# Two-layer modulated transformer block with pooled, neighbourhood, latent attention and feed-forward

A Trainium2 kernel in Tile, and a series of changes to it. Each change is traced through the code, then its result is given.

A prelude normalises six 128-row token tiles (`x_prep`), transposes them on the tensor engine into `xnt` (`x_turn`), and forms the first modulation vectors block by block (`ada_mm`, `column`). `mod(b)` scales and shifts feature block b of `xnt` into a high part `hhi` and a low part `hlo`, and `u_mm(b)` multiplies that block by two prepared weights `w0` into PSUM. Many matmuls carry precision by splitting operands into F32R pairs and summing three products. Two layers then run the pool, attention and feed-forward branches as Python generators, whose issue order `Sched` chooses from a time model. Tile derives all semaphores from the tile accesses and hands out pool slots by tag, so a read is ordered behind the writes that stand before it in the code.

## The inputs

The reference program's inputs, by name, type and shape:

~~~text
x: float32 [1, 512, 1024]
c: float32 [1, 1024]
ctx: float32 [1, 256, 1024]
c_ctx: float32 [1024]
w_ada: float32 [2, 1024, 6144]
b_ada: float32 [2, 6144]
norm_pre1: float32 [2, 1024]
norm_post1: float32 [2, 1024]
norm_pre2: float32 [2, 1024]
norm_post2: float32 [2, 1024]
w_in: float32 [2, 1024, 5920]
na_rpb: float32 [2, 8, 15, 31]
pool_w: float32 [2, 4, 128, 128]
pool_scale: float32 [2, 512]
mla_q_norm: float32 [2, 512]
w_uq: float32 [2, 512, 768]
mla_kv_norm: float32 [2, 256]
w_ukv: float32 [2, 256, 1024]
w_branch: float32 [2, 3, 512, 1024]
w_o: float32 [2, 1024, 1024]
w_up: float32 [2, 1024, 5632]
conv_w: float32 [2, 3, 5632]
conv_b: float32 [2, 5632]
w_down: float32 [2, 2816, 1024]
~~~

## The kernel

This version passes the check below. Parts that the changes do not touch are left out, as marked.

~~~python
import math
from contextlib import ExitStack
import concourse.bass as bass
import concourse.tile as tile
from concourse import mybir
from concourse.masks import make_identity
F32 = mybir.dt.float32
F32R = mybir.dt.float32r
AF = mybir.ActivationFunctionType
ALU = mybir.AluOpType
AX = mybir.AxisListType
PSUM = bass.MemoryType.PSUM
DRAM = bass.MemoryType.DRAM
D = 1024
KD = 8
SX = 512
SC = 256
NL = 2
EPS = 1e-6
FF = 2816
NFT = FF // 128
NEG = -1.0e30
HP = 100
BC = 704
PACE0, PACE1 = 12000.0, 6000.0
POOL_NORM = ()
KGAP = 800.0
T_PRI, S_PRI, K_PRI = 2, 0, 1
DRATE = 360.0
APOOL = (7, 9, 11, 13)
NF, XDVE = 3, (1, 3, 5)
START = [(0, 0), (1, 0), (0, 1), (1, 1), (1, 2), (1, 3), (1, 4), (1, 5), (0, 2), (2, 0), (0, 3), (2, 1), (0, 4)]
ATT_SCALE = 96 ** -0.5
W_Q, W_K, W_V, W_U, W_CQ, W_CKV, W_KR, W_G = 0, 4, 8, 12, 16, 20, 22, 23
NWIN = 47
BIAS_OF_BLOCK = (0, 1, 1, 2)
BAND0 = (0, 8, 24, 32)
class Need:
    def __init__(self, reads=(), takes=(), at=0.0):
        self.reads, self.takes, self.at = reads, takes, at
class Sched:
    HOP = 230.0
    SLACK = 1500.0
    def __init__(self):
        self.t = 0.0
        self.ready, self.last, self.slots, self.slot_of = {}, {}, {}, {}
        self.busy = {}
        self.npool, self.by = 0, {}
        self.back, self.end = None, 0.0
    def pool(self, pool, bufs):
        return _Pool(self, pool, bufs)
    def took(self, key, bufs, name):
        sl = self.slots.setdefault(key, [])
        war = 0.0
        if len(sl) >= bufs:
            old = min(sl, key=lambda x: self.last.get(x, 0.0))
            sl.remove(old)
            war = self.last.get(old, 0.0)
        sl.append(name)
        self.ready[name] = self.last[name] = war
    def free_at(self, key, bufs):
        sl = self.slots.get(key, [])
        return 0.0 if len(sl) < bufs else min(self.last.get(x, 0.0) for x in sl) + self.HOP
    def put(self, eng, start, dur):
        q = self.busy.setdefault(eng, [])
        while len(q) > 40:
            q.pop(0)
        lo = q[0][0] if q else 0.0
        start = max(start, lo)
        for n, (a, b) in enumerate(q):
            if start + dur <= a:
                q.insert(n, (start, start + dur))
                return start + dur
            start = max(start, b)
        q.append((start, start + dur))
        return start + dur
    def op(self, eng, dur, outs, ins, late=0.0):
# ... lines 78 to 100 left out
    def when(self, w):
        t = w.at
        for x in w.reads:
            t = max(t, self.ready.get(x.name, 0.0) + self.HOP + self.SLACK)
        for p, tag, bufs in w.takes:
            t = max(t, p.free_at(tag, bufs))
        return t
    def step(self, u):
        w = next(u[3])
        u[2] = w if callable(w) or isinstance(w, Need) else self.t + w
    def run(self, gens):
        live = [[p, n, 0.0, g] for n, (p, g) in enumerate(gens)]
        while live:
            best = None
            for u in live + ([self.back] if self.back else []):
                w = u[2]
                if callable(w):
                    if not w():
                        continue
                    w = u[2] = self.t
                if isinstance(w, Need):
# ... lines 122 to 134 left out
    def background(self, g):
        self.flush()
        self.back = [-1, 0, self.t, g]
    def flush(self):
        while self.back:
            try:
                next(self.back[3])
            except StopIteration:
                self.back = None
class _Pool:
    def __init__(self, sch, pool, bufs):
        self.sch, self.pool, self.bufs = sch, pool, bufs
        sch.npool += 1
        self.id = sch.npool
    def tile(self, shape, dt, tag=None, bufs=None, name=None):
        kw = {} if bufs is None else {"bufs": bufs}
        t = self.pool.tile(shape, dt, tag=tag or name, name=name, **kw)
        self.sch.took((self.id, tag or name), bufs or self.bufs, t.name)
        return t
    def free_at(self, tag, bufs):
        return self.sch.free_at((self.id, tag), bufs or self.bufs)
class _Eng:
    BASE = {"V": (69.0, 1.042), "A": (93.0, 0.834), "P": (146.0, 2.107)}
    def __init__(self, sch, key, eng):
        self.sch, self.key, self.eng = sch, key, eng
    def __getattr__(self, op):
        f = getattr(self.eng, op)
        def call(*a, **kw):
            r = f(*a, **kw)
            outs, ins, n, psum, ptr = [], [], 0, False, 0
            for k, v in list(enumerate(a)) + list(kw.items()):
                if hasattr(v, "shape") and hasattr(v, "name"):
                    (outs if k in ("out", "accum_out", 0) else ins).append(v.name)
                    m = 1
                    for d in v.shape[1:]:
# ... lines 170 to 187 left out
    def __init__(self, sch, nc):
        self.vector = _Eng(sch, "V", nc.vector)
        self.scalar = _Eng(sch, "A", nc.scalar)
        self.gpsimd = _Eng(sch, "P", nc.gpsimd)
        self.sync = _Eng(sch, "D", nc.sync)
        self.tensor = nc.tensor
def body(tc, I, out):
# ... lines 195 to 197 left out
    def mm(out, lhsT, rhs, start, stop):
        n = 1
        for d in rhs.shape[1:]:
            n *= d
        sch.pe(max(n, 256) * 0.4167 + 2.5 if rhs.dtype == F32R else max(n, 16) * 1.667, out.name, [lhsT.name, rhs.name])
        nc.tensor.matmul(out=out, lhsT=lhsT, rhs=rhs, start=start, stop=stop)
    def tr(out, in_):
        sch.pe(109, out.name, [in_.name])
        nc.tensor.transpose(out=out, in_=in_, identity=ident)
    const = es.enter_context(tc.tile_pool(name="const", bufs=1))
    dram = es.enter_context(tc.tile_pool(name="dram", bufs=1, space=DRAM))
    wp = sch.pool(es.enter_context(tc.tile_pool(name="wp", bufs=1)), 1)
    sm = es.enter_context(tc.tile_pool(name="sm", bufs=8))
    ad = es.enter_context(tc.tile_pool(name="ad", bufs=1))
    psum = {}
    pes = [ExitStack()]
    def psum_pools(name, nmm, n1):
        pes[0].close()
        pes[0] = ExitStack()
        psum["mm"] = sch.pool(pes[0].enter_context(tc.tile_pool(name="mm" + name, bufs=nmm, space=PSUM, reuse_waits="tile")), nmm)
        if n1:
            psum["p1"] = sch.pool(pes[0].enter_context(tc.tile_pool(name="p1" + name, bufs=n1, space=PSUM, reuse_waits="tile")), n1)
    class _P:
        def __init__(self, k):
            self.k = k
        def tile(self, *a, **kw):
            return psum[self.k].tile(*a, **kw)
        def free_at(self, tag, bufs):
            return psum[self.k].free_at(tag, bufs)
# ... lines 227 to 231 left out
    ident = const.tile([128, 128], F32, name="ident")
    make_identity(tc.nc, ident)
    ones = const.tile([128, 128], F32, name="ones")
    nc.vector.memset(ones, 1.0)
    sel = const.tile([128, 4], F32, name="sel")
# ... lines 237 to 239 left out
    mhalf = const.tile([128, 8], F32, name="mhalf")
    nc.vector.memset(mhalf, -0.5)
    rope_c = const.tile([128, 768], F32, name="rope_c")
    xs = [dram.tile([SX, D], F32, name=f"xs{i}") for i in range(3)]
    cs = [dram.tile([SC, D], F32, name=f"cs{i}") for i in range(2)]
    moda = [dram.tile([2, 6 * D], F32, name=f"moda{i}") for i in range(NL)]
    accd = [dram.tile([8, 128, 768], F32, name=f"accd{i}") for i in range(NL)]
    gated = [dram.tile([8, 128, 768], F32, name=f"gated{i}") for i in range(NL)]
    cnt = {"lo": 0}
    def split(src, n, hi, lo, eng=None, scale=None):
        if scale is not None:
            nc.scalar.activation(out=hi, in_=src, func=AF.Copy, scale=scale)
            nc.vector.scalar_tensor_tensor(out=lo, in0=src, scalar=scale, in1=hi.bitcast(F32),
                                           op0=ALU.mult, op1=ALU.subtract)
            return
        nc.scalar.copy(out=hi, in_=src)
        cnt["lo"] += 1
        e = eng or (nc.gpsimd if cnt["lo"] % 3 == 0 else nc.vector)
        e.tensor_sub(out=lo, in0=src, in1=hi.bitcast(F32))
    class W:
        def __init__(self, src, shape, scale=None):
            self.src, self.shape, self.scale = src, shape, scale
            self.raw = self.w = None
            self.n = 1
            for s_ in shape:
                self.n *= s_
        def dma(self):
            if self.raw is None:
                self.raw = wp.tile([128, 1024], F32, tag="raw", bufs=3, name="raw")
                nc.sync.dma_start(out=self.raw[:, :self.n], in_=self.src)
        def prep(self, pool=wp):
            if self.w is None:
                self.dma()
                n = self.n
                hi = pool.tile([128, 1024], F32R, tag="whl", bufs=4, name="whi")
                lo = pool.tile([128, 1024], F32R, tag="whl", bufs=4, name="wlo")
                split(self.raw[:, :n], n, hi[:, :n], lo[:, :n], scale=self.scale)
                if len(self.shape) == 2:
                    r = lambda t: t[:, :n].rearrange("p (k c) -> p k c", k=self.shape[0])
                else:
                    r = lambda t: t[:, :n].rearrange("p (a k c) -> p a k c", a=self.shape[0], k=self.shape[1])
                self.w, self.whi, self.wlo = (r(hi), r(lo)), hi, lo
            return self.w
    def dense(tasks):
        ws = []
        for w, _ in tasks:
            if w is not None and w not in ws:
                ws.append(w)
        pos = {id(w): n for n, w in enumerate(ws)}
        def ahead(n):
            for m in range(n, min(n + 2, len(ws))):
                ws[m].dma()
            if n < len(ws):
                ws[n].prep()
        ahead(0)
        seen = set()
        for w, g in tasks:
            if w is not None:
                w.prep()
                if id(w) not in seen:
                    seen.add(id(w))
                    ahead(pos[id(w)] + 1)
                yield Need([w.whi, w.wlo], [MM])
            yield from g(w.w if w is not None else None)
    def parts(T):
        return [(0, SX), (SX, T)] if T > SX else [(0, T)]
    def mm3(ps, w, mov, nk, T):
        (wh, wl), (mh, ml) = w, mov
        n = 0
        for k in range(nk):
# ... lines 310 to 313 left out
            if k < nk - 1:
                yield 0
    def evac(ps, hi, lo, scale=None):
        if scale is None:
            nc.scalar.copy(out=hi, in_=ps)
            nc.vector.tensor_sub(out=lo, in0=ps, in1=hi.bitcast(F32))
        else:
            nc.scalar.activation(out=hi, in_=ps, func=AF.Copy if isinstance(scale, float) else AF.Identity, scale=scale)
            nc.vector.scalar_tensor_tensor(out=lo, in0=ps, scalar=scale, in1=hi.bitcast(F32),
                                           op0=ALU.mult, op1=ALU.subtract)
    def rstd_of(ss, ss2=None):
        r = sm.tile([128, 1], F32, tag="rstd", name="rstd")
        nc.gpsimd.tensor_scalar(out=r, in0=ss, scalar1=1.0 if ss2 is None else ss2, scalar2=D * EPS,
                                op0=ALU.mult if ss2 is None else ALU.add, op1=ALU.add)
        nc.gpsimd.tensor_tensor(out=r, in0=r, in1=mhalf[:, 0:1], op=ALU.pow)
        return r
    st = const.tile([128, 8, 2], F32, name="st")
    tch = sm.tile([128, 16], F32, tag="tch", bufs=2, name="tch")
    cin = sm.tile([128, 16], F32, tag="cin", bufs=1, name="cin")
    nc.sync.dma_start(out=cin, in_=I["c2"])
    nc.scalar.activation(out=tch, in_=cin, func=AF.Tanh, scale=0.5)
    nc.vector.scalar_tensor_tensor(out=tch, in0=tch, scalar=1.0, in1=cin, op0=ALU.add, op1=ALU.mult)
    nc.vector.tensor_scalar_mul(out=st.rearrange("p k s -> p (k s)"), in0=tch, scalar1=0.5)
    def ada_end(l, ch, ps, ns):
        sec, half = ch // 2, ch % 2
        gain = {1: "norm_pre1", 2: "norm_post1", 4: "norm_pre2", 5: "norm_post2"}.get(sec)
        cols = slice(ch * 512, (ch + 1) * 512)
        bt = ad.tile([2, 512], F32, tag="adab", bufs=1, name="adab")
        nc.sync.dma_start(out=bt, in_=I["b_ada2"][l, :, cols])
        rt = ad.tile([2, 512], F32, tag="adar", bufs=1, name="adar")
        nc.vector.tensor_add(out=rt, in0=ps[0:2, :], in1=bt)
        if gain is not None:
            gt = ad.tile([2, 512], F32, tag="adag", bufs=1, name="adag")
# ... lines 347 to 351 left out
    def ada_raw(l, ch, q):
        raw = wp.tile([128, 1024], F32, tag="raw", bufs=3, name="rawa")
        nc.sync.dma_start(out=raw, in_=I["w_ada"][l, ch, q])
        return raw
    def ada_back(items, pace):
        for l, ch, ns in items:
            accs = [ad.tile([128, 512], F32, tag="adacc", bufs=2, name="adacc") for _ in range(ns)]
            for q in range(4):
                raw = ada_raw(l, ch, q)
                yield Need([raw])
                for k in (2 * q, 2 * q + 1):
                    w = raw[:, (k % 2) * 512:(k % 2 + 1) * 512]
                    for s in range(ns):
                        sc = st[:, k, s:s + 1]
                        if k == 0:
                            nc.vector.tensor_scalar_mul(out=accs[s], in0=w, scalar1=sc)
                        else:
                            nc.vector.scalar_tensor_tensor(out=accs[s], in0=w, scalar=sc, in1=accs[s],
                                                           op0=ALU.mult, op1=ALU.add)
                yield pace
            yield Need(accs, [P1])
            ps = ps1.tile([128, 512], F32, tag="p1", name="adaps")
            for s in range(ns):
                mm(out=ps[0:2, :], lhsT=sel[:, 2 * s:2 * s + 2], rhs=accs[s], start=s == 0, stop=s == ns - 1)
            ada_end(l, ch, ps, ns)
    def load_mod(l, sec, s, pool, tag):
        t = pool.tile([128, D], F32, tag=tag, name="modt")
        nc.sync.dma_start(out=t, in_=moda[l][s:s + 1, sec * D:(sec + 1) * D].to_broadcast([128, D]))
        return t
    def norm_to_h(xt, A, B, pool, hhi, hlo, tt, late=False):
        ss = sm.tile([128, 1], F32, tag="ss", name="ss")
        t = pool.tile([128, D], F32, tag="ht", bufs=2, name="ht")
# ... lines 384 to 390 left out
        for g in range(2):
            yield Need([t], [P1])
            ps = ps1.tile([128, 512], F32, tag="p1", name="hps")
# ... lines 394 to 397 left out
    def softmax_tail(P, n, s):
        r = sm.tile([128, 1], F32, tag="rs", name="rs")
        nc.vector.reciprocal(out=r, in_=s)
        nc.vector.tensor_scalar_mul(out=P[:, :n], in0=P[:, :n], scalar1=r)
    def transpose_n(P, n):
        ps = ps1.tile([128, 512], F32, tag="p1", name="tps")
        for i in range(n):
            tr(ps[:, i * 128:(i + 1) * 128], P[:, i * 128:(i + 1) * 128])
        return ps
    def first2(w0, w1, mov, T, dst):
        ws = (w0.prep(), w1.prep())
        for _ in ws:
            dst.append(pmm.tile([128, 1024], F32, tag="mm", name="f2ps"))
# ... lines 411 to 425 left out
    def token_chain(g, tt):
        yield from g
        tokens[tt] = sch.end
    SIDES = ("left", "right")
    hes = ExitStack()
    hp = hes.enter_context(tc.tile_pool(name="hp0", bufs=1, side="left", reuse_waits="tile"))
    hhi = hp.tile([128, KD, 768], F32R, tag="hhi", name="hhi")
    hlo = hp.tile([128, KD, 768], F32R, tag="hlo", name="hlo")
    f2 = []
    with tc.tile_pool(name="pre0", bufs=1, side="right", reuse_waits="tile") as pre:
        pre = sch.pool(pre, 1)
        sel34 = pre.tile([34, 2], F32, name="sel34")
        nc.vector.memset(sel34, 0.0)
        nc.vector.tensor_copy(out=sel34[0:2], in_=ident[0:2, 0:2])
        nc.vector.tensor_copy(out=sel34[32:34], in_=ident[32:34, 32:34])
        st34 = pre.tile([128, 8, 34], F32R, name="st34")
        nc.gpsimd.memset(st34.bitcast(F32), 0.0)
        nc.vector.tensor_copy(out=st34[:, :, 0:2], in_=st)
        nc.vector.tensor_sub(out=st34[:, :, 32:34], in0=st, in1=st34[:, :, 0:2].bitcast(F32))
        adac = pre.tile([128, 3, 8], F32, name="adac")
        nc.sync.dma_start(out=adac, in_=I["ada_c"])
        nc.vector.tensor_scalar(out=adac[:, 0], in0=adac[:, 0], scalar1=32.0, scalar2=None, op0=ALU.mult)
        nc.vector.tensor_scalar(out=adac[:, 1], in0=adac[:, 1], scalar1=1.0, scalar2=None, op0=ALU.add)
        NRAW = 5
        xnt = pre.tile([128, KD, 768], F32, tag="xnt", name="xnt")
        raws, xin = {}, {}
        def raw_load(n):
            if n < 16:
                raws[n] = pre.tile([128, 1024], F32, tag="raw0", bufs=NRAW, name="raw0")
                nc.sync.dma_start(out=raws[n], in_=I["w_ada0"][n // 2, n % 2])
        def x_load(i):
            xin[i] = pre.tile([128, D], F32, tag="xt", bufs=6, name="xt")
            src, r = (I["x"], i) if i < 4 else (I["ctx"], i - 4)
            nc.sync.dma_start(out=xin[i], in_=src[r * 128:(r + 1) * 128, :])
        w0 = [W(I["w_in"][0, W_U + 3 - n], (8, 128)) for n in range(2)]
        for f, n in START:
            (raw_load, x_load, lambda n: w0[n].dma())[f](n)
        ahl, evs, col = {}, {}, {}
        def x_prep(i):
            xt = xin[i]
            ss = sm.tile([128, 1], F32, tag="ss", name="ss")
            sq = pre.tile([128, D], F32, tag="sq", name="sq")
            nc.scalar.activation(out=sq, in_=xt, func=AF.Square, accum_out=ss)
            r = rstd_of(ss)
            nc.vector.tensor_scalar_mul(out=xt, in0=xt, scalar1=r)
        def x_turn(i):
            ps = pmm.tile([128, 1024], F32, tag="mm", name="xps")
            for k in range(KD):
                tr(ps[:, k * 128:(k + 1) * 128], xin[i][:, k * 128:(k + 1) * 128])
            (nc.vector.tensor_copy if i in XDVE else nc.scalar.copy)(out=xnt[:, :, i * 128:(i + 1) * 128],
                                                                     in_=ps.rearrange("p (k c) -> p k c", k=KD))
        def ada_split(n):
            if 2 * NF <= n < 16:
                hi = pre.tile([128, 1024], F32R, tag="ahl", bufs=6, name="ahi")
                lo = pre.tile([128, 1024], F32R, tag="ahl", bufs=6, name="alo")
                nc.scalar.copy(out=hi, in_=raws[n])
                (nc.gpsimd if n in APOOL else nc.vector).tensor_sub(out=lo, in0=raws[n], in1=hi.bitcast(F32))
                raw_load(n + NRAW)
                ahl[n] = hi, lo
        def ada_mm(n):
            if n >= 16:
                return
            b, q = n // 2, n % 2
            if q == 0:
                evs[b] = [ps1.tile([128, 512], F32, tag="p1", name="adaps")]
            ps = evs[b][0]
            for kk in range(4):
                k = 4 * q + kk
                if b < NF:
                    mm(out=ps[0:2, 0:256], lhsT=st[:, k, :], rhs=raws[n][:, kk * 256:(kk + 1) * 256], start=k == 0, stop=k == 7)
                    continue
                for x, w in enumerate(ahl[n]):
                    mm(out=ps[0:34, 0:256], lhsT=st34[:, k, :], rhs=w[:, kk * 256:(kk + 1) * 256],
                       start=k + x == 0, stop=k + x == 8)
            if b < NF:
                raw_load(n + NRAW)
            if q:
                rows = 2 if b < NF else 34
                ev = pre.tile([34, 256], F32, tag="ev", bufs=2, name="ev")
                nc.vector.tensor_copy(out=ev[0:rows], in_=ps[0:rows, 0:256])
                evs[b].append(ev[0:rows])
        def column(b):
            if b >= KD:
                return
            ps, ev = evs[b]
            for z in range(2):
                mm(out=ps[:, 256 + 2 * z:258 + 2 * z], lhsT=ev[:, z * 128:(z + 1) * 128], rhs=sel34[0:ev.shape[0]], start=True, stop=True)
            ab = pre.tile([128, 4], F32, tag="ab", bufs=4, name="ab")
            nc.vector.tensor_scalar(out=ab[:, 0:2], in0=ps[:, 256:258], scalar1=adac[:, 1, b:b + 1],
                                    scalar2=adac[:, 0, b:b + 1], op0=ALU.add, op1=ALU.mult)
            nc.vector.tensor_scalar(out=ab[:, 2:4], in0=ps[:, 258:260], scalar1=adac[:, 2, b:b + 1], scalar2=None, op0=ALU.add)
            col[b] = ab
        def mod(b):
            if b >= KD:
                return
            ab = col[b]
            for s in range(2):
                c = slice(0, SX) if s == 0 else slice(SX, 768)
                A, B = ab[:, s:s + 1], ab[:, 2 + s:3 + s]
                nc.scalar.activation(out=hhi[:, b, c], in_=xnt[:, b, c], func=AF.Identity, scale=A, bias=B)
                nc.vector.tensor_scalar(out=xnt[:, b, c], in0=xnt[:, b, c], scalar1=A, scalar2=B, op0=ALU.mult, op1=ALU.add)
                nc.vector.tensor_sub(out=hlo[:, b, c], in0=xnt[:, b, c], in1=hhi[:, b, c].bitcast(F32))
        def u_mm(b):
            if b == 0:
                f2.extend(pmm.tile([128, 1024], F32, tag="mm", name="f2ps") for _ in range(2))
            for c in (slice(0, SX), slice(SX, 768)):
                for q in range(2):
                    wh, wl = w0[q].prep()
                    for n, (ww, mv) in enumerate(((wh, hhi), (wl, hhi), (wh, hlo))):
                        mm(out=f2[q][:, c], lhsT=ww[:, b, :], rhs=mv[:, b, c], start=b + n == 0, stop=b + n == 9)
        ada_split(0)
        x_prep(0)
        ada_split(1)
        x_prep(1)
        ada_mm(0)
        x_turn(0)
        x_prep(2)
        ada_mm(1)
        x_turn(1)
        x_prep(3)
        x_prep(4)
        x_turn(2)
        x_turn(3)
        column(0)
        ada_split(2)
        x_prep(5)
        ada_mm(2)
        x_turn(4)
        x_turn(5)
        mod(0)
        ada_split(3)
        ada_mm(3)
        w0[0].prep(pre)
        ada_split(4)
        w0[1].prep(pre)
        ada_split(5)
        column(1)
        mod(1)
        for b in range(KD):
            ada_mm(2 * b + 4)
            ada_mm(2 * b + 5)
            ada_split(2 * b + 6)
            ada_split(2 * b + 7)
            column(b + 2)
            mod(b + 2)
            u_mm(b)
    sch.background(ada_back([(0, ch, 2) for ch in range(4, 12)], PACE0))
    for l in range(NL):
        last = l == NL - 1
        TA = 768
        TQ = SX if last else 768
        NTT = TQ // 128
        h = (hhi, hlo)
        sA, sB = SIDES if l == 0 else SIDES[::-1]
        def pool_(st_, name, side, bufs=1):
            return sch.pool(st_.enter_context(tc.tile_pool(name=f"{name}{l}", bufs=bufs, side=side, reuse_waits="tile")), bufs)
        def win(i, scale=None):
            return W(I["w_in"][l, i], (8, 128), scale)
        if l == 0:
            nc.sync.dma_start(out=rope_c, in_=I["rope_c"])
        gn = sm.tile([128, 10], F32, tag="gn", bufs=2, name="gn")
# ... lines 587 to 589 left out
        def gate(w, tgt):
            ps = pmm.tile([128, 1024], F32, tag="mm", name="gps")
            yield from mm3(ps, w, h, 8, TQ)
            nc.scalar.activation(out=tgt, in_=ps[:, :TQ], func=AF.Tanh, scale=0.5)
        def branch(w, o, tg):
            ps = pmm.tile([128, 1024], F32, tag="mm", name="mps")
            yield from mm3(ps, w, o, 4, TQ)
            return nc.vector.scalar_tensor_tensor(out=tg, in0=tg, scalar=1.0, in1=ps[:, :TQ], op0=ALU.add, op1=ALU.mult)
        OFF = ((16, 0, SX), (16 + SX + 16, SX, SC))
        NP = 16 + SX + 16 + (SC + 16 if not last else 0)
# ... lines 600 to 602 left out
        ophi = pb.tile([128, 4, TQ], F32R, tag="ophi", name="ophi")
        oplo = pb.tile([128, 4, TQ], F32R, tag="oplo", name="oplo")
        pool_d = {}
        def pool_u(g, ps=None):
            def run(w):
                p = ps
                if p is None:
                    p = pmm.tile([128, 1024], F32, tag="mm", name="ups")
                    yield from mm3(p, w, h, 8, TQ)
                eng = nc.vector if g > 1 else nc.gpsimd
                u = pb.tile([128, 816], F32, tag="u", bufs=2, name="u")
                eng.memset(u[:, :NP], 0.0)
                for o, t0, n in strs:
                    nc.scalar.copy(out=u[:, o:o + n], in_=p[:, t0:t0 + n])
                s = u
                for step in range(g + 1):
                    s2 = pb.tile([128, 816], F32, tag="s", bufs=2, name="s")
# ... lines 620 to 627 left out
                ic = pb.tile([128, 768], F32, tag="ic", bufs=2, name="ic")
                nc.sync.dma_start(out=ic, in_=I["icnt"][g:g + 1, :].to_broadcast([128, 768]))
                dd = pb.tile([128, 768], F32, tag="dd", bufs=2, name="dd")
# ... lines 631 to 633 left out
                dh = pb.tile([128, 1, TQ], F32R, tag="dh", bufs=4, name="dh")
                dl = pb.tile([128, 1, TQ], F32R, tag="dl", bufs=4, name="dl")
                split(dd[:, :TQ], TQ, dh[:, 0], dl[:, 0], nc.vector)
                pwr = pb.tile([128, 128], F32, tag="pwr", bufs=4, name="pwr")
                nc.sync.dma_start(out=pwr, in_=I["pool_w"][l, g])
                pwh = pb.tile([128, 1, 128], F32R, tag="pwh", bufs=4, name="pwh")
                pwl = pb.tile([128, 1, 128], F32R, tag="pwl", bufs=4, name="pwl")
# ... lines 641 to 643 left out
        def pool_mix(g):
            def run(_):
                ps = pmm.tile([128, 1024], F32, tag="mm", name="pwps")
                yield from mm3(ps, *pool_d[g], 1, TQ)
                evac(ps[:, :TQ], ophi[:, g], oplo[:, g], pscale[:, g:g + 1])
            return run
        def blk(t):
            return t.rearrange("p (b r c) -> p b r c", b=8, r=8)
        def rowm(t):
            return t.rearrange("p (r b c) -> p b r c", b=8, r=8)
        def evac_na(ps, hi, lo, T):
            evac(rowm(ps[:, :SX]), blk(hi[:, :SX]), blk(lo[:, :SX]))
            if T > SX:
                evac(ps[:, SX:T], hi[:, SX:T], lo[:, SX:T])
        qkvt = {}
        def na_proj(p, which):
            def run(w):
                T = TQ if which == "q" else TA
                ps = pmm.tile([128, 1024], F32, tag="mm", name=which + "ps")
                yield from mm3(ps, w, h, 8, T)
                if which != "v":
                    hi = na.tile([128, 768], F32R, tag="qkv", bufs=10, name=which + "h")
                    lo = na.tile([128, 768], F32R, tag="qkv", bufs=10, name=which + "l")
                    evac_na(ps, hi, lo, T)
                    qkvt[p, which] = (hi, lo)
                    return
                v = na.tile([128, 768], F32, tag="qkv", bufs=10, name="v")
                nc.scalar.copy(out=blk(v[:, :SX]), in_=rowm(ps[:, :SX]))
                nc.scalar.copy(out=v[:, SX:], in_=ps[:, SX:TA])
                qkvt[p, "v"] = v
            return run
        def na_vt(p):
            def run(_):
                v = qkvt[p, "v"]
                vt = na.tile([128, 10, 128], F32, tag="vt", bufs=2, name="vt")
                srcs = [v[:, 8 * BAND0[j] + 128 * hf:8 * BAND0[j] + 128 * hf + 128] for j in range(4) for hf in range(2)]
                srcs += [v[:, SX + i * 128:SX + (i + 1) * 128] for i in range(2)]
                for i0 in range(0, 10, 4):
                    tp = ps1.tile([128, 512], F32, tag="p1", name="vtps")
# ... lines 683 to 691 left out
        def na_unit(p, e, j):
# ... lines 693 to 696 left out
            if (p, e) not in biast:
                biast[p, e] = na.tile([128, 3, 256], F32, tag="bias", bufs=2, name="bt")
                nc.sync.dma_start(out=biast[p, e], in_=I["rpbg"][l, 2 * p + e])
            if p not in opst:
                opst[p] = ps1.tile([128, 512], F32, tag="p1", name="ops")
                left[p] = 8
            bt, ops = biast[p, e], opst[p]
            S = ps1.tile([128, 512], F32, tag="p1", name="S")
# ... lines 705 to 709 left out
            P = na.tile([128, 512], F32, tag="P", bufs=3, name="P")
            mx = sm.tile([128, 4], F32, tag="mx", name="mx")
            with tc.high_priority(HP):
# ... lines 713 to 717 left out
                sx = sm.tile([128, 3], F32, tag="sx", name="sx")
# ... lines 719 to 724 left out
            PT = na.tile([128, 512], F32, tag="PT", bufs=3, name="PT")
# ... lines 726 to 735 left out
        def na_ctx_unit(p, e):
# ... lines 737 to 740 left out
            S = ps1.tile([128, 512], F32, tag="p1", name="Sc")
# ... lines 742 to 745 left out
            mx = sm.tile([128, 4], F32, tag="mx", name="mxc")
            with tc.high_priority(HP):
                nc.vector.reduce_max(out=mx[:, 0:2], in_=S.rearrange("p (q k) -> p q k", q=2), axis=AX.X)
                nc.vector.tensor_scalar_mul(out=mx[:, 2:4], in0=mx[:, 0:2], scalar1=-1.0)
                P = na.tile([128, 512], F32, tag="P", bufs=3, name="Pc")
                sx = sm.tile([128, 3], F32, tag="sx", name="sxc")
# ... lines 752 to 758 left out
            PT = na.tile([128, 512], F32, tag="PT", bufs=3, name="PTc")
            nc.scalar.copy(out=PT, in_=tp)
            yield Need([PT], [P1])
            opc = ps1.tile([128, 512], F32, tag="p1", name="opc")
# ... lines 763 to 769 left out
        def pool_gate(d):
            def g(w):
                tgs[d] = pb.tile([128, TQ], F32, tag="tg", bufs=3, name="tg")
                yield from gate(w, tgs[d])
            return g
        def pool_branch(d):
            def m(w):
                yield from branch((w[0][:, d % 2], w[1][:, d % 2]), (ophi, oplo), tgs[d])
                nc.sync.dma_start(out=accd[l][d, :, :TQ], in_=tgs[d])
            return m
        def na_merge(d, pool):
            def g(w):
                tgs[d] = pool.tile([128, TQ], F32, tag="tgn", bufs=2, name="tgn")
                yield from gate(w, tgs[d])
            def m(w):
                ac = pool.tile([128, TQ], F32, tag="ac", bufs=2, name="acn")
                nc.sync.dma_start(out=ac, in_=accd[l][d, :, :TQ])
                yield from branch((w[0][:, d % 2], w[1][:, d % 2]), (nahi, nalo), tgs[d])
                nc.gpsimd.tensor_add(out=ac, in0=ac, in1=tgs[d])
                nc.sync.dma_start(out=accd[l][d, :, :TQ], in_=ac)
            return g, m
        def mla_gate(d):
            def g(w):
                tg = na.tile([128, TQ], F32, tag="tg", bufs=2, name="tg")
                yield from gate(w, tg)
                nc.sync.dma_start(out=gated[l][d, :, :TQ], in_=tg)
            return g
        ready = set()
        def mark(x):
            def run(_):
                ready.add(x)
                return
                yield
            return run
        def qkv_tasks(p):
            return [(win(W_Q + p, 0.125), na_proj(p, "q")), (win(W_V + p), na_proj(p, "v")),
                    (win(W_K + p), na_proj(p, "k")), (None, na_vt(p)), (None, mark(p))]
        def wbr(br):
            return [W(I["w_br"][l, br, d // 2], (2, 4, 128)) if d % 2 == 0 else None for d in range(8)]
        def pairs(ws):
            return [ws[d - d % 2] for d in range(8)]
# ... lines 811 to 825 left out
        nahi = oap.tile([128, 4, TQ], F32R, tag="nahi", name="nahi")
        nalo = oap.tile([128, 4, TQ], F32R, tag="nalo", name="nalo")
# ... lines 828 to 835 left out
        def stream():
            while units:
                p = units[0][0]
                if p not in ready:
                    yield lambda p=p: p in ready
                    continue
                yield Need([*qkvt[p, "q"], *qkvt[p, "k"]], [P1])
                if units and units[0][0] == p:
                    yield from units.pop(0)[1]()
# ... lines 845 to 852 left out
        cqh = cqp.tile([128, 4, TQ], F32R, tag="cqh", name="cqh")
        cql = cqp.tile([128, 4, TQ], F32R, tag="cql", name="cql")
        ckh = cqp.tile([128, 2, 768], F32R, tag="ckh", name="ckh")
        ckl = cqp.tile([128, 2, 768], F32R, tag="ckl", name="ckl")
        krt = cqp.tile([128, 768], F32, tag="krt", name="krt")
        rope_s = cqp.tile([128, 768], F32, tag="rope_s", name="rope_s")
# ... lines 859 to 861 left out
        def kr_task(w):
            ps = pmm.tile([128, 1024], F32, tag="mm", name="krps")
            yield from mm3(ps, w, h, 8, TA)
            kt2 = cr.tile([128, 768], F32, tag="kt2", bufs=1, name="kt2")
            for ro, rr in ((64, 96), (32, 0)):
                nc.vector.tensor_mul(out=krt[ro:ro + 32], in0=ps[ro:ro + 32, :TA], in1=rope_c[ro:ro + 32])
                nc.vector.tensor_mul(out=kt2[ro:ro + 32], in0=ps[rr:rr + 32, :TA], in1=rope_s[rr:rr + 32])
                nc.gpsimd.tensor_add(out=krt[ro:ro + 32], in0=krt[ro:ro + 32], in1=kt2[ro:ro + 32])
        cst = {}
        def c_task(key, i, T):
            def run(w):
                ps = pmm.tile([128, 1024], F32, tag="mm", name="cps")
                yield from mm3(ps, w, h, 8, T)
                r = cr.tile([128, T], F32, tag="raw" + key, bufs=4 if key == "q" else 2, name="craw")
                nc.vector.tensor_copy(out=r, in_=ps[:, :T])
                s = cr.tile([128, 768], F32, tag="csq", bufs=2, name="csq")
                nc.scalar.activation(out=s[:, :T], in_=ps[:, :T], func=AF.Square)
                if i:
                    t_ = cr.tile([128, 768], F32, tag="ctot", bufs=2, name="ctot")
# ... lines 881 to 885 left out
        def c_norm1(key, nt, T):
            def run(_):
                nb = T // 128
                tot = cst[key, "t"]
                ps = ps1.tile([128, 512], F32, tag="p1", name="ssps")
                for i in range(nb):
                    mm(out=ps[:, i:i + 1], lhsT=tot[:, i * 128:(i + 1) * 128], rhs=ones[:, 0:1], start=True, stop=True)
                rc = sm.tile([128, 8], F32, tag="rc", bufs=2, name="rc")
# ... lines 894 to 897 left out
                for i in range(nb):
                    rb = cr.tile([128, 128], F32, tag="rb", bufs=6, name="rb")
# ... lines 900 to 903 left out
        def c_norm2(key, nt, T, gg, dh, dl):
            def run(_):
                nb = T // 128
                yield Need(cst[key, "rb"], [MM])
                rs = pmm.tile([128, 1024], F32, tag="mm", name="rsps")
# ... lines 909 to 935 left out
        om = mp.tile([128, 4, TQ], F32, tag="om", name="om")
        kqe = ExitStack()
        kqp = pool_(kqe, "kq", sA)
        Kt = [[kqp.tile([128, 768], F32R, tag=f"K{e}{x}", name=f"K{e}{x}") for x in range(2)] for e in range(2)]
        Qt = [[kqp.tile([128, TQ], F32R, tag=f"Q{e}{x}", name=f"Q{e}{x}") for x in range(2)] for e in range(2)]
        KR = ((0, 96), (0, 128))
# ... lines 942 to 949 left out
        V = ml.tile([128, 6, 8, 128], F32R, tag="V", bufs=1, name="V")
        def v_task(w):
            wvh, wvl = w
            for tt in range(6):
                ps = ps1.tile([128, 512], F32, tag="p1", name="vps")
# ... lines 955 to 963 left out
        GAP = KGAP
        def piece(wk, mov, nk, a, b, res):
            yield Need((), [P1])
            ps = ps1.tile([128, 512], F32, tag="p1", name="pps")
# ... lines 968 to 976 left out
        def rope_task(g):
            def run(w):
                rh = ml.tile([128, TQ], F32R, tag="rh", bufs=1, name="rh")
                rl = ml.tile([128, TQ], F32R, tag="rl", bufs=1, name="rl")
                for a, b in parts(TQ):
                    ts = []
                    for q, tab in enumerate((rope_c, rope_s)):
                        r = []
                        yield from piece((w[0][:, q], w[1][:, q]), (cqh, cql), 4, a, b, r)
                        t = ml.tile([128, 512], F32, tag="rt", bufs=2, name="rt")
# ... lines 987 to 993 left out
        def pair_task(p):
            def run(w):
                for key, mov, nk, k0, T in (("k", (ckh, ckl), 2, 4, TA), ("q", (cqh, cql), 4, 0, TQ)):
                    hi = ml.tile([128, T], F32R, tag=key + "h", bufs=1, name=key + "h")
                    lo = ml.tile([128, T], F32R, tag=key + "l", bufs=1, name=key + "l")
# ... lines 999 to 1019 left out
        NU = len(units) // 8
        pairs_ = [(hd, qp) for hd in range(8) for qp in range(2 if last else 3)]
        NP_ = 4
        ptile, flow = {}, {"s": 0, "t": 0}
        def scores(hd, qp, q2):
            e = hd % 2
            kr0, kr1 = KR[e]
            S = pmm.tile([128, 1024], F32, tag="mm", name="S")
            mx = sm.tile([128, 6], F32, tag="mx", name="mxm")
            P = ml.tile([128, 768], F32, tag="P", bufs=NP_, name="P")
# ... lines 1030 to 1061 left out
        def apply(hd, qp):
# ... lines 1063 to 1067 left out
            pth, ptl = [ml.tile([128, 6, 256], F32R, tag=t, bufs=2, name=t) for t in ("pth", "ptl")]
# ... lines 1069 to 1076 left out
            tp = ps1.tile([128, 512], F32, tag="p1", name="tps")
# ... lines 1078 to 1085 left out
            po = ps1.tile([128, 512], F32, tag="p1", name="po")
# ... lines 1087 to 1092 left out
            o1 = ml.tile([128, 256], F32, tag="o1", bufs=1, name="o1")
# ... lines 1094 to 1096 left out
        def sstream():
            for hd, qp, q2 in units:
                if hd not in hready:
                    yield lambda hd=hd: hd in hready
                yield lambda: flow["s"] - flow["t"] < NP_
                yield Need(Kt[hd % 2] + Qt[hd % 2], [MM])
                scores(hd, qp, q2)
        def tstream():
            yield lambda: "v" in hready
            while pairs_:
                yield from apply(*pairs_.pop(0))
        def kq_tasks():
            rw = [W(I["w_qr"][l, g], (2, 4, 128)) for g in range(2)]
            pw = [W(I["w_qk"][l, p], (6, 128)) for p in range(4)]
            ts = [(rw[0], rope_task(0)), (pw[0], pair_task(0)), (None, place(0)), (None, place(1)),
                  (W(I["w_uv"][l], (2, 512)), v_task), (pw[1], pair_task(1)), (None, place(2)), (None, place(3)),
                  (rw[1], rope_task(1)), (pw[2], pair_task(2)), (None, place(4)), (None, place(5)),
                  (pw[3], pair_task(3)), (None, place(6)), (None, place(7))]
            return ts
# ... lines 1116 to 1120 left out
        mt = hes.enter_context(tc.tile_pool(name=f"mt{l}", bufs=1, side=sB, reuse_waits="tile"))
        mhi = mt.tile([128, KD, 768], F32R, tag="mhi", name="mhi")
        mlo = mt.tile([128, KD, 768], F32R, tag="mlo", name="mlo")
        oh = pool_(aes, "oh", sA)
        omhi = oh.tile([128, 4, TQ], F32R, tag="omhi", name="omhi")
        omlo = oh.tile([128, 4, TQ], F32R, tag="omlo", name="omlo")
# ... lines 1127 to 1132 left out
        def wo_dma(n):
            if n < 16 and n not in wo_raw:
                hf, k = n // 8, n % 8
                wo_raw[n] = wow.tile([128, 512], F32, tag="wor", bufs=3, name="wor")
                nc.sync.dma_start(out=wo_raw[n], in_=I["w_o"][l, k * 128:(k + 1) * 128, hf * 512:(hf + 1) * 512])
        def wo_prep(n):
            if n < 16 and n not in wo_w:
                wo_dma(n)
                wh = wow.tile([128, 512], F32R, tag="wohl", bufs=20, name="woh")
                wl = wow.tile([128, 512], F32R, tag="wohl", bufs=20, name="wol")
                split(wo_raw[n], 512, wh, wl)
                wo_w[n] = (wh, wl)
        with tc.tile_pool(name=f"mg{l}", bufs=2, side=sB, reuse_waits="tile") as mg_:
            mg_ = sch.pool(mg_, 2)
            def mla_merge(d):
                def m(w):
                    tg = mg_.tile([128, TQ], F32, tag="tg", bufs=4, name="tgm")
                    nc.sync.dma_start(out=tg, in_=gated[l][d, :, :TQ])
                    ac = mg_.tile([128, TQ], F32, tag="ac", bufs=4, name="acm")
# ... lines 1152 to 1169 left out
        y = fp.tile([128, NTT, D], F32, tag="y", name="y")
        f2 = []
        tokens.clear()
        with tc.tile_pool(name=f"wo{l}", bufs=1, side=sA, reuse_waits="tile") as wo:
            wo = sch.pool(wo, 1)
            mods, ssy, ydone = {}, {}, set()
            def wo_chain(tt):
# ... lines 1177 to 1182 left out
                xt = wo.tile([128, D], F32, tag="xt", bufs=2, name="xt")
# ... lines 1184 to 1188 left out
            def wo_task():
                G = [load_mod(l, 2, s, wo, f"m2{s}") for s in range(NTT // 4 + (NTT % 4 > 0))]
                for hf in range(2):
# ... lines 1192 to 1196 left out
                    for tt in range(NTT):
                        ps = pmm.tile([128, 1024], F32, tag="mm", name="yps")
# ... lines 1199 to 1205 left out
                        if hf == 0:
                            ssy[tt] = sm.tile([128, 2], F32, tag="ssy", bufs=6, name="ssy")
                        sq = wo.tile([128, 512], F32, tag="sq", bufs=2, name="sq")
# ... lines 1209 to 1224 left out
        y = fp.tile([128, NTT, D], F32, tag="y", name="y2")
        cw = fc.tile([128, 44, 4], F32, tag="cw", name="cw")
        nc.sync.dma_start(out=cw, in_=I["conv"][l])
        cvt, gts = {}, {}
        def up_task(n):
            def run(w):
                if n < 2:
                    ps = f2[n]
                else:
                    ps = pmm.tile([128, 1024], F32, tag="mm", name="ffps")
                    yield from mm3(ps, w, h2, 8, TQ)
                c = cw[:, n]
                t = fc.tile([128, TQ], F32, tag="cv", bufs=4, name="cv")
# ... lines 1238 to 1249 left out
                gh = fg.tile([128, TQ], F32R, tag="g", bufs=9, name="gh")
                gl = fg.tile([128, TQ], F32R, tag="g", bufs=9, name="gl")
# ... lines 1252 to 1254 left out
                for hf in range(2):
                    wr = fb.tile([128, 512], F32, tag="wdr", bufs=2, name="wdr")
                    nc.sync.dma_start(out=wr, in_=I["w_down"][l, it * 128:(it + 1) * 128, hf * 512:(hf + 1) * 512])
                    wh = fb.tile([128, 512], F32R, tag="wdhl", bufs=16, name="wdh")
                    wl = fb.tile([128, 512], F32R, tag="wdhl", bufs=16, name="wdl")
# ... lines 1260 to 1263 left out
        def down(tt, its, first):
            ps = pmm.tile([128, 1024], F32, tag="mm", name="dps")
# ... lines 1266 to 1278 left out
        def down_task(its, first):
            def run(_):
                for tt in range(NTT):
                    yield from down(tt, its, first)
            return run
# ... lines 1284 to 1300 left out
        with tc.tile_pool(name=f"po{l}", bufs=1, side=sA, reuse_waits="tile") as po_:
# ... lines 1302 to 1305 left out
            def end_down():
                parts3 = {}
                def half(tt, hf, its):
                    if (tt, hf) not in parts3:
                        parts3[tt, hf] = pmm.tile([128, 1024], F32, tag="mm", name="dps")
# ... lines 1311 to 1320 left out
                for n, (tt, hf) in enumerate(units):
                    yield from half(tt, hf, pend[-1:] if n < 3 else pend)
                    ps = parts3[tt, hf]
                    if hf == 0:
                        ssy[tt] = sm.tile([128, 2], F32, tag="ssy", bufs=6, name="ssy")
# ... lines 1326 to 1333 left out
            def end_chain(tt):
# ... lines 1335 to 1343 left out
                xt = po_.tile([128, D], F32, tag="xt", bufs=2, name="xt")
                nc.sync.dma_start(out=xt, in_=src[i * 128:(i + 1) * 128, :])
                r = rstd_of(ssy[tt][:, 0:1], ssy[tt][:, 1:2])
                t = po_.tile([128, D], F32, tag="ht", bufs=2, name="pt")
# ... lines 1348 to 1364 left out
def _arrays(i):
# ... lines 1366 to 1431 left out
    C = np.concatenate([np.cos(ar), np.cos(ar), np.cos(ac), np.cos(ac)], 0)
    S = np.concatenate([-np.sin(ar), np.sin(ar), -np.sin(ac), np.sin(ac)], 0)
    C = np.concatenate([C, np.ones((32, SC))], 1)
    S = np.concatenate([S, np.zeros((32, SC))], 1)
# ... lines 1436 to 1446 left out
def kernel(**inputs):
# ... lines 1448 to 1452 left out
    for name, a in _arrays(inputs).items():
        arrays[f"in_{name}"] = a
        I[name] = nc.dram_tensor(f"in_{name}", a.shape, mybir.dt.from_np(a.dtype), kind="ExternalInput").ap()
    out = nc.dram_tensor("out_0", (SX, D), F32, kind="ExternalOutput").ap()
# ... lines 1457 to 1461 left out
~~~

## The check

Each version is built for the chip and then run in the instruction-level simulator with its race detector on. The run must end, and the outputs must be finite and agree with the reference within bounds. A version can fail by a data race (a PSUM bank conflict among them), a semaphore race, a deadlock, NaN or inf, wrong values, a read of memory that it has not written, or a refusal by the build. The simulator fills memory that was never written with NaN and refuses most reads of bytes that still belong to an earlier tile. Tile gives a tile its slot at its first write; tiles of one tag take their slots in the order in which the code first writes them, while other ready work may be reordered; a deadlock over slots is found when the kernel is built.

## Change 1, to the kernel above

~~~diff
--- before.py
+++ after.py
@@ -28,7 +28,7 @@
 T_PRI, S_PRI, K_PRI = 2, 0, 1
 DRATE = 360.0
 APOOL = (7, 9, 11, 13)
-NF, XDVE = 3, (1, 3, 5)
+NF, XDVE = 4, (1, 3, 5)
 START = [(0, 0), (1, 0), (0, 1), (1, 1), (1, 2), (1, 3), (1, 4), (1, 5), (0, 2), (2, 0), (0, 3), (2, 1), (0, 4)]
 ATT_SCALE = 96 ** -0.5
 W_Q, W_K, W_V, W_U, W_CQ, W_CKV, W_KR, W_G = 0, 4, 8, 12, 16, 20, 22, 23
@@ -567,7 +567,6 @@
             ada_split(2 * b + 6)
             ada_split(2 * b + 7)
             column(b + 2)
-            mod(b + 2)
             u_mm(b)
     sch.background(ada_back([(0, ch, 2) for ch in range(4, 12)], PACE0))
     for l in range(NL):
~~~

The change raises `NF` from 3 to 4, so a fourth block's modulation product reads `raws` directly in F32, and deletes the `mod(b + 2)` call from the loop over `KD`. Two things are to be checked: whether every slice `hhi[:, b]` and `hlo[:, b]` is written before `u_mm(b)` reads it, and whether each `raws[n]` is loaded exactly once, before its reader, through the `raw0` slots.

`mod(b)` writes `hhi[:, b, c]` with `nc.scalar.activation` and `hlo[:, b, c]` with `nc.vector.tensor_sub`, for both ranges `c`. The prelude is printed whole from the `hhi` tile to the loop, and after the diff it calls `mod(0)` and `mod(1)`: slices 0 and 1 of eight. The loop still calls `u_mm(b)` for b from 0 to 7.

Trips 0 and 1 find their slices. In trip 2 `column(4)` stores `col[4]`, and `u_mm(2)` then issues its first matmul with `wh` against `hhi[:, 2, 0:512]`. Those bytes have no writer before them, so there is nothing for Tile to wait on. On a chip, leftover SBUF contents would enter `f2`.

`START` loads `raws` 0 to 4, `ada_mm(0)` to `ada_mm(7)` load 5 to 12, and `ada_split(8)` to `ada_split(10)` load 13 to 15. Each index comes once, five ahead of its reader, so `raw0` holds. The break is `u_mm(2)` reading a part of `hhi` that was never written.

Verdict: it reads memory that it has not written, or goes out of bounds.

Result: the version read memory that it had not written, or went out of bounds.

~~~text
RuntimeError: Attempt to read data for sbuf tensor hhi_112 (id: 14) accessed memory that's uninitialized
~~~

## Change 2, to the kernel above

~~~diff
--- before.py
+++ after.py
@@ -28,7 +28,7 @@
 T_PRI, S_PRI, K_PRI = 2, 0, 1
 DRATE = 360.0
 APOOL = (7, 9, 11, 13)
-NF, XDVE = 3, (1, 3, 5)
+NF, XDVE = 4, (1, 3, 5)
 START = [(0, 0), (1, 0), (0, 1), (1, 1), (1, 2), (1, 3), (1, 4), (1, 5), (0, 2), (2, 0), (0, 3), (2, 1), (0, 4)]
 ATT_SCALE = 96 ** -0.5
 W_Q, W_K, W_V, W_U, W_CQ, W_CKV, W_KR, W_G = 0, 4, 8, 12, 16, 20, 22, 23
~~~

The change raises `NF` from 3 to 4, so block 3 of the first modulation product reads `raws[6]` and `raws[7]` directly in F32 instead of split pairs from `ahl`. Two things are to be checked: whether each `raw_load(n + NRAW)` still runs once and before `raws` is read at that index, and whether block 3's `ps` rows, `ev` and `sel34` slice agree in `column`.

`START` loads `raws` 0 to 4. With `NF` at 4, `ada_mm(0)` to `ada_mm(7)` each end in `raw_load(n + NRAW)`, giving 5 to 12. `ada_split` acts for `2 * NF <= n < 16`, and its calls 8, 9 and 10 load 13, 14 and 15. Sixteen indices are each loaded once.

The load of `raws[n + 5]` stands behind the matmuls or the split that read `raws[n]`. `raws[6]` and `raws[7]` are loaded in `ada_mm(1)` and `ada_mm(2)`, before the loop; their readers run in trip 1, ahead of `ada_split(8)`, which keeps loads 12 and 13 in order.

Block 3 multiplies the two columns of `st[:, k, :]` into `ps[0:2, 0:256]`, starting at k 0 and stopping at k 7. By the Trainium skill's PSUM page the first matmul overwrites and the other seven add. `rows` is 2, so `ev[0:2]` is stored, and `sel34[0:ev.shape[0]]` is the 2×2 identity. Both operands in `column` have two partitions, and all rows read were written.

Verdict: it passes the check.

Result: the version passed the check.

## Change 3, to the kernel above

~~~diff
--- before.py
+++ after.py
@@ -271,8 +271,8 @@
             if self.w is None:
                 self.dma()
                 n = self.n
-                hi = pool.tile([128, 1024], F32R, tag="whl", bufs=4, name="whi")
-                lo = pool.tile([128, 1024], F32R, tag="whl", bufs=4, name="wlo")
+                hi = wp.tile([128, 1024], F32R, tag="whl", bufs=4, name="whi")
+                lo = wp.tile([128, 1024], F32R, tag="whl", bufs=4, name="wlo")
                 split(self.raw[:, :n], n, hi[:, :n], lo[:, :n], scale=self.scale)
                 if len(self.shape) == 2:
                     r = lambda t: t[:, :n].rearrange("p (k c) -> p k c", k=self.shape[0])
~~~

The change makes `W.prep` take its `whi` and `wlo` tiles from `wp` always, ignoring the `pool` argument that the `w0` calls pass as `pre`. Two things are to be checked: whether the four `whl` slots of `wp` hold both `w0` pairs until the last `u_mm` without another `prep` needing one, and whether `wp` and `pre` together fit in SBUF.

`w0[0].prep(pre)` and `w0[1].prep(pre)` each make one `whi` and one `wlo`, which is four tiles for the four `whl` slots of `wp`. In the printed prelude the other `prep` calls are those in `u_mm`; they find `self.w` set and return the same tiles.

The next new `whl` tile stands after `u_mm(7)` in the code. Its first write waits for the matmuls that read the `w0` tile in that slot. Those matmuls need `hhi`, `hlo`, the `w0` pairs and `f2`, and no later weight, so the wait ends. Tiles of one tag are first written in code order, so no later weight overtakes `w0`.

A `whl` tile is 4 KiB per partition. `wp` already keeps four for `dense`, so it stays at 16 KiB plus 12 KiB of `raw`. `pre` loses its own 16 KiB and keeps `xnt` 24, `raw0` 20, `xt` 24, `sq` 4, `ahl` 24 and `ev` 2, about 99 KiB with the small tiles. Memory use falls, so both pools fit.

Verdict: it passes the check.

Result: the version passed the check.

## Change 4, to the kernel above

~~~diff
--- before.py
+++ after.py
@@ -560,7 +560,6 @@
         w0[1].prep(pre)
         ada_split(5)
         column(1)
-        mod(1)
         for b in range(KD):
             ada_mm(2 * b + 4)
             ada_mm(2 * b + 5)
~~~

The change deletes the `mod(1)` call that stands between `column(1)` and the loop over `KD`, leaving `mod(0)` before it and `mod(b + 2)` inside it. Two things are to be checked: whether `hhi[:, 1]` and `hlo[:, 1]` are written before `u_mm(1)` and the later `mm3` calls on `h` read them, and whether the four `ab` slots still turn over in order with each `col[b]` read.

Slice b of `hhi` and `hlo` is filled by `mod(b)`, once per stream range. After the diff the prelude, printed whole from the `hhi` tile to the loop, calls `mod(0)` before the loop and `mod(b + 2)` inside it. Trips 0 to 5 give slices 2 to 7, and trips 6 and 7 return at `b >= KD`. The slices written are 0 and 2 to 7.

Trip 0 ends in `u_mm(0)`, which reads slice 0. Trip 1 ends in `u_mm(1)`, whose first matmul takes `wh` with `hhi[:, 1, 0:512]`. `x_turn` filled `xnt[:, 1]`, but that is a different tile. The matmul has no writer of its operand to wait for; on a chip it would add leftover bytes into `f2`.

`column(1)` still writes its `ab` tile and stores `col[1]`, which then has no reader. Its slot is free after those two writes, and `column(5)`, which makes the sixth tile for four slots, can take it. The `ab` order holds, and the break is `u_mm(1)` reading the unwritten slice of `hhi`, before any `mm3` on `h`.

Verdict: it reads memory that it has not written, or goes out of bounds.

Result: the version read memory that it had not written, or went out of bounds.

~~~text
RuntimeError: Attempt to read data for sbuf tensor hhi_112 (id: 14) accessed memory that's uninitialized
~~~
